# A change to a kernel

A Trainium2 kernel in raw Bass. Each change is traced through the code before it is run; then its result is given, and at the end why.

## The inputs

From the reference program:

~~~python
D_MODEL = 1024
BATCH = 1
SEQ = 512
DEPTH = 2
PLE_DIM = 256
ROPE_THETA = 500000.0
MAX_POS_OFFSET = 4096
A_HEAD_DIM = 64
A_HEADS = D_MODEL // (2 * A_HEAD_DIM)
A_ROT = A_HEAD_DIM // 4
A_PATTERNS = ((128, 1), (512, 4), (2048, 16))
B_HEADS = D_MODEL // 128
B_Q_LORA = 3 * D_MODEL // 8
B_KV_LORA = D_MODEL // 4
B_NOPE = 64
B_ROPE = 32
B_V = 64
C_HEAD_DIM = 64
C_HEADS = D_MODEL // (2 * C_HEAD_DIM)
C_ROT = C_HEAD_DIM // 4
D_FF = 256 * math.ceil(8 * D_MODEL / 3 / 256)
CONV_WIDTH = 3
Q_BLOCK = 128
LN_EPS = 1e-5
RMS_EPS = 1e-6
NEG_INF = -1e30
N_AB = (DEPTH + 1) // 2
N_C = DEPTH // 2
ALPHA = (2 * DEPTH) ** 0.25
BETA = (8 * DEPTH) ** -0.25
A_WIDTH = A_HEADS * A_HEAD_DIM
AB_IN = 3 * A_WIDTH + B_Q_LORA + B_KV_LORA + B_ROPE
AB_MIX = A_WIDTH + B_HEADS * B_V
C_QK = C_HEADS * 2 * C_HEAD_DIM
C_MIX = C_HEADS * 2 * C_HEAD_DIM
N_BRANCH = 4
BRANCH_WIDTH = D_MODEL // N_BRANCH
HEAD_DIM = 64
NSA_HEADS = BRANCH_WIDTH // HEAD_DIM
NSA_CMP_LEN = 32
def setup_inputs(seed=0):
    out = dict(first_inputs(seed))
    for name, value in second_inputs(seed + 1).items():
        if name != "x":
            out[name + "_2"] = value
    return out
def setup_inputs(seed=0):
    import zlib
    import numpy as np
    out = dict(_drawn_inputs(seed))
    spreads = {}
    factors = {'ab_q_norm': 8.0,
     'ab_kv_norm': 8.0,
     'c_subln': 8.0,
     'ffn_conv_b': 7.645,
     'cmp_pos_2': 5.358,
     'cmp_b1_2': 21.996,
     'cmp_b2_2': 8.0}
    for name, (base, spread) in spreads.items():
        noise = np.random.default_rng([zlib.crc32(name.encode()), seed]).standard_normal(out[name].shape)
        drawn = base * np.exp(spread * noise) if base else spread * noise
        out[name] = __import__('jax').numpy.asarray(drawn.astype(out[name].dtype))
    for name, factor in factors.items():
        out[name] = (out[name] * factor).astype(out[name].dtype)
    return out
~~~

## The kernel

This version passes the check below. Parts that the changes do not touch are left out, as marked.

~~~python
import math
from contextlib import ExitStack
import numpy as np
import concourse.bass as bass
from concourse import mybir
F32 = mybir.dt.float32
F32R = mybir.dt.float32r
BF16 = mybir.dt.bfloat16
I32 = mybir.dt.int32
ALU = mybir.AluOpType
ACT = mybir.ActivationFunctionType
AX_X = mybir.AxisListType.X
P = 128
S = 512
D = 1024
KD = D // P
ST = S // P
DEPTH = 2
HD = 64
A_HEADS = 8
B_HEADS, B_NOPE, B_ROPE, B_QK = 8, 64, 32, 96
# ... lines 22 to 33 left out
RING = 2
# ... lines 35 to 39 left out
        for key in keys:
            self.add(key)
    def add(self, key):
        assert key not in self.value, key
# ... lines 44 to 70 left out
BLOCKS = block_plan()
AT = {key: n for n, key in enumerate(BLOCKS)}
# ... lines 73 to 83 left out
TABS = {}
# ... lines 85 to 91 left out
NTABS = _at
# ... lines 93 to 97 left out
def weight_stream(a):
# ... lines 99 to 104 left out
    for n, key in enumerate(BLOCKS):
        kind, at = key[0], key[1:]
# ... lines 107 to 125 left out
        elif kind == "vC":
            half, i = divmod(at[0], 4)
# ... lines 128 to 132 left out
        elif kind in ("gate", "up"):
            put(n, _tile(a["ffn_w_" + kind][at[0]][:, P * at[1]:P * at[1] + P]))
        elif kind == "down":
            layer, half, i = at
# ... lines 137 to 205 left out
        for lo in range(0, P, width):
# ... lines 207 to 217 left out
def table_pack():
# ... lines 219 to 232 left out
    for lo in range(0, P, B_ROPE):
# ... lines 234 to 242 left out
    half = HD // 8
    inv = np.float32(ROPE_THETA) ** (-np.arange(half, dtype=np.float32) / np.float32(half))
    full = np.zeros(P, np.float32)
    for lo in (0, HD):
# ... lines 247 to 287 left out
def attention_units():
    units = [("A", j) for j in range(A_HEADS // 2)] + [("B", j) for j in range(B_HEADS // 2)]
# ... lines 290 to 296 left out
UNITS = attention_units()
# ... lines 298 to 307 left out
ROPES = rope_jobs()
ROPES_1 = len(ROPES) - 5 * DEPTH
ROPE_AT = {key: n for n, key in enumerate(ROPES)}
# ... lines 311 to 321 left out
def build(nc, dram, out):
    ctx = ExitStack()
    with ctx:
        def sb(name, shape, dt=F32):
# ... lines 326 to 341 left out
        work = sb("work", [P, 6, S])
# ... lines 343 to 358 left out
        banks = ctx.enter_context(nc.psum_tensor("bank", [P, 8, S], F32))
        psum = [banks[:, i, :] for i in range(8)]
# ... lines 361 to 371 left out
        def parts(name, kb, *shape, base=region_at):
            size = 4 * int(np.prod(shape))
            return [nc.alloc_sbuf_tensor_at(f"{name}_{part}", [P, *shape], F32R, offset=base + int(1024 * kb) + i * size)
                    for i, part in enumerate(("hi", "lo"))]
# ... lines 376 to 380 left out
        LATE_KB = REGION - (NTABS - TABS["cos2"]) / KB
        late = place(LATE_KB, NTABS - TABS["cos2"])
# ... lines 383 to 387 left out
        perm_a, perm_b = tab("perm_a", P), tab("perm_b", P)
# ... lines 389 to 401 left out
        qk_a = place(64, 8, S)
# ... lines 403 to 407 left out
        cos_a, sin_a = rope_a[:, 0, :], rope_a[:, 1, :]
        cos_b, sin_b = place(116, S), place(118, S)
        qk_c = place(64, 16, S)
        v_c = place(96, ST, KD * P)
        square = place(64, KD, S)
        hid_kb = 2 * KF
        hid = parts("hid", 32, KF, S)
# ... lines 415 to 417 left out
        square_sum, late_sum, drift, drift_sq = (place(120 + 2 * j, S) for j in range(4))
        square_late = place(0, 4, S)
        gained = parts("gained", 80, KD, S)
        p_in_t = place(40 + 2 * hid_kb, 2, S)
        p_parts = parts("p", 0, 2, S, base=prob_at)
        rope_parts = parts("rope", 4, 2, S, base=prob_at)
        sig_p = place(96, KD, S)
        kcvc = prob[:, 0, :]
        blocks_x = prob[:, 1:3, :].rearrange("p t (l n) -> p (t l) n", n=CMP_N)
        blocks = nc.alloc_sbuf_tensor_at("blocks", [P, CMP_LEN, 2, 2, CMP_N], F32R, offset=region_at + 32 * 1024)
        hid_sum = place(116.5, 2, 2 * CMP_N)
        pool_u, pool_a, pool_b = (place(32 + i * 2 * (PAD + S) / KB, 2, PAD + S) for i in range(3))
# ... lines 430 to 453 left out
        full = [sem(f"slot{i}_full") for i in range(RING)]
# ... lines 455 to 459 left out
        half_done, block_done = sem("half_done"), sem("block_done")
# ... lines 461 to 464 left out
        v_stored = sem("v_stored")
        rope_raw, rope_split, rope_perm, roped = sem("rope_raw"), sem("rope_split"), sem("rope_perm"), sem("roped")
        rope_freed, rope_sined = sem("rope_freed"), sem("rope_sined")
        lat_raw, qb_stored, kb_stored = sem("lat_raw"), sem("qb_stored"), sem("kb_stored")
        squared, summed, std_ready, normed = sem("squared"), sem("summed"), sem("std_ready"), sem("normed")
        scored, maxed, exped, scaled = sem("scored"), sem("maxed"), sem("exped"), sem("scaled")
# ... lines 471 to 489 left out
        T = {}
# ... lines 491 to 550 left out
        def done(key):
            return AT[key] + 1
# ... lines 553 to 555 left out
        def _(sp):
# ... lines 557 to 568 left out
            for n in range(len(BLOCKS) // RING * RING, len(BLOCKS)):
                sp.wait_ge(split_ready, 2 * (n - RING + 1))
                sp.dma_start(ring[:, n % RING, :], dram["weights"][n]).then_inc(full[n % RING], 16)
# ... lines 572 to 576 left out
        def _(pe):
            def half_of(n, h):
                pe.wait_ge(split_ready, 2 * n + (h + 1))
            def arrived(key, h=0):
                half_of(AT[key], h)
                return both(w_parts, np.s_[:, AT[key] % RING, :])
            def passes(bank, lhs, rhs, start, stop):
                pe.matmul(bank, lhs[0], rhs[0], start=start, stop=False, skip_group_check=True)
                pe.matmul(bank, lhs[0], rhs[1], start=False, stop=False, skip_group_check=True)
                return pe.matmul(bank, lhs[1], rhs[0], start=False, stop=stop, skip_group_check=True)
            def cols_of(pair, lo, n):
                return pair[0][:, lo:lo + n], pair[1][:, lo:lo + n]
            def project(key, bank, rhs, ready=None, halfway=None):
                w = arrived(key)
                for k in range(KD):
                    if k == KD // 2:
                        mm.then_inc(half_done, 1)
                        if halfway:
                            halfway()
                        arrived(key, 1)
                    if ready:
                        pe.wait_ge(parts_ready, T["parts"][ready + (k,)])
                    mm = passes(bank, cols_of(w, k * P, P), rhs(k), k == 0, k == KD - 1)
# ... lines 600 to 605 stand in the diff
                    half_of(first + h, 0)
                for k in range(KD):
                    if k == KD // 2:
                        for h in range(2):
                            half_of(first + h, 1)
                    pe.wait_ge(parts_ready, T["parts"][ready + (k,)])
                    for h in range(2):
                        mm = passes(two_banks[h], cols_of(w[h], k * P, P), moved(k), k == 0, k == KD - 1)
                        if k == KD - 3:
                            mm.then_inc(half_done, 1)
                        if k == KD - 1:
                            mm.then_inc(block_done, 1)
            def project_third(key, bank, part):
                w = arrived(key)
                for j in range(8 * part, 8 * part + 8):
                    k, p = divmod(j, 3)
                    if j == 12:
                        mm.then_inc(half_done, 1)
                        arrived(key, 1)
                    mm = pe.matmul(bank, cols_of(w, k * P, P)[p == 2], moved(k)[p == 1], start=(j == 0), stop=(j == 23),
# ... lines 626 to 641 stand in the diff
            def tokens_values(keys, lhs, banks, width, per, ready=None):
                for i, key in enumerate(keys):
                    w = arrived(key)
                    if ready:
                        pe.wait_ge(parts_ready, T["parts"][ready + (i * per + per - 1,)])
                    for j in range(per):
                        if j == per // 2:
                            mm.then_inc(half_done, 1)
                            arrived(key, 1)
                        for st in range(ST):
                            k = i * per + j
                            mm = passes(banks[st], cols_of(lhs(k), st * P, P), cols_of(w, j * width, width), k == 0,
                                        k == len(keys) * per - 1)
                    mm.then_inc(block_done, 1)
            def scores(u, i, q, k, extra, causal=False):
# ... lines 657 to 663 left out
                for more in extra(u):
                    for c in range(2):
                        o, lhs, rhs = more(at[c], u, c, i)
                        mm = pe.matmul(o, lhs, rhs, start=False, stop=True, skip_group_check=True)
                mm.then_inc(scored, 1)
            def heads_in_pairs(units, q, k, v, extra, causal=False, seed=None, between=None, last_rope=None,
# ... lines 670 to 695 left out
                for u, i in turns[:AHEAD]:
# ... lines 697 to 699 left out
                    if last_rope and i == 0:
                        turn_pairs(last_rope, perm_a, P)
                        pe.wait_ge(rope_freed, ROPE_AT[last_rope] + 1)
                if last_rope:
                    pe.wait_ge(roped, ROPE_AT[last_rope] + 1)
                if opened:
                    opened()
                for n, (u, i) in enumerate(turns):
# ... lines 708 to 718 left out
                    if between:
                        between(n)
                    if n >= 2:
                        u, h = halves[n // 2 - 1]
# ... lines 723 to 729 stand in the diff
                    if t == 0:
                        pe.wait_ge(pt_stored, TURN_AT[(u, ST - 1)] + 1)
                        pe.wait_ge(attended, g - 1)
                    mm = pe.matmul(psum[6 + g % 2], v(u, t), pt[:, g % 2, t, :], start=(t == 0), stop=(t == ST - 1),
                                   skip_group_check=True)
                    if t == ST - 1:
                        mm.then_inc(weighed, 1)
# ... lines 737 to 745 stand in the diff
                    t = TURN_AT[(u, i)]
                    pe.wait_ge(scaled, 2 * t + 2)
                    pe.wait_ge(pt_stored, t - 1)
# ... lines 749 to 754 stand in the diff
                    values(units[-1], i)
            def shift_of(i):
# ... lines 757 to 845 left out
            def per_layer(layer):
                for n in range(KD):
                    if n == 0:
                        pe.wait_ge(parts_ready, T["parts"][("p", layer)])
# ... lines 850 to 860 left out
            def mixer_a():
                tokens_values([("vA", i) for i in range(4)], moved, [psum[i][:] for i in range(4)], S, 2, ready=("x", 0))
                pe.wait_ge(inputs_in, 16 * N_INPUTS)
                for n in range(5):
                    if n < 4:
                        pe.wait_ge(v_stored, T["v"][("A", n)])
                    else:
                        pe.wait_ge(lat_raw, 1)
                    project(("lat", n), psum[n % 4][:], moved)
                w = arrived(("kpe", 0))
                pe.wait_ge(lat_raw, 2)
                for k in range(KD):
                    if k == 5:
                        arrived(("kpe", 0), 1)
                    mm = passes(psum[1][0:B_QK, :], cols_of(w, k * B_QK, B_QK), moved(k), k == 0, k == KD - 1)
# ... lines 876 to 882 stand in the diff
                        pe.wait_ge(rope_freed, ROPE_AT[("kpe",)] + 1)
                    else:
                        pe.wait_ge(lat_raw, 5 if t == 0 else t + 1)
                    turn_last = (lambda: turn_pairs(("qkA", t - 1), perm_a, P)) if t else (
                        lambda: turn_pairs(("kpe",), perm_b, B_QK))
                    project(("qkA", t), psum[t % 4][:], moved, halfway=turn_last)
# ... lines 889 to 891 left out
            def mixer_b():
                pe.wait_ge(parts_ready, T["parts"][("lat", 4)])
                for i in range(3):
                    w = arrived(("qup", i))
                    for c in range(2):
                        n = 2 * i + c
                        if n >= 4:
                            pe.wait_ge(attended, GROUP_AT[("A", n - 2)] + 1)
                        for k in range(3):
                            if 3 * c + k == 4:
                                mm.then_inc(half_done, 1)
# ... lines 903 to 908 left out
                for j in range(4):
                    if j == 2:
                        mm.then_inc(half_done, 1)
                        arrived(("kvk", 0), 1)
                    if j < 2:
                        pe.wait_ge(rope_freed, ROPE_AT[("qB", j)] + 1)
                    else:
                        pe.wait_ge(qb_stored, 2 * j - 2)
                    for k in range(2):
                        lo = j * 2 * P + k * P
                        mm = passes(psum[j][:], cols_of(w, lo, P), moved(3 + k), k == 0, k == 1)
                mm.then_inc(block_done, 1)
                pe.wait_ge(roped, ROPE_AT[("qB", 1)] + 1)
                pe.wait_ge(qb_stored, 8)
                tokens_values([("kvv", 0)], lambda k: moved(3 + k), [psum[4 + i][:] for i in range(4)], S, 2)
# ... lines 924 to 935 stand in the diff
                def k(u, c):
                    return qk_a[half(c), 4 + u[1], :] if u[0] == "A" else k_b[0:B_QK, 2 * u[1] + c, :]
# ... lines 938 to 951 stand in the diff
                        pe.wait_ge(rope_freed, ROPE_AT[("qkC", t - 4)] + 1)
                    if t == 1:
                        pe.wait_ge(v_stored, T["v"][("C", 7)])
                    project(("qkC", t), psum[t % 4][:], moved,
                            halfway=(lambda: turn_pairs(("qkC", t - 1), perm_a, P)) if t else None)
            def heads_c():
# ... lines 958 to 964 stand in the diff
                    mm = pe.matmul(psum[g][rows, :], ones[:, 0:32], square[:, n, :], start=True, stop=True)
                    if n % 4 == 3:
# ... lines 967 to 981 left out
            def compress(layer, i):
                if i == 0:
                    pe.wait_ge(parts_ready, T["parts"][("blocks", layer)])
                w = arrived(("w1", layer, i))
                for l in range(8):
                    if l == 4:
                        mm.then_inc(half_done, 1)
# ... lines 989 to 1083 left out
            def heads_second(layer):
                half = lambda c: slice(HD * c, HD * c + HD)
# ... lines 1086 to 1091 left out
                def gate_third(n):
                    t, part = divmod(n, 3)
# ... lines 1094 to 1114 left out
                heads_in_pairs([u for u in UNITS if len(u) == 3 and u[1] == layer], q, k, v, extra, causal=True, seed=seed,
                               between=gate_third, second=conv_read, opened=pools_read)
# ... lines 1117 to 1181 left out
        def _(act):
# ... lines 1183 to 1187 left out
            def raw(job, dst, src, scale=1.0, bias=None):
                if bias is None:
                    ins = act.activation(dst, src, ACT.Copy, scale=scale)
                else:
                    ins = act.activation(dst, src, ACT.Identity, bias=bias, scale=scale)
                ins.then_inc(rope_raw, 1)
            def raw_upper(job, src, scale=1.0):
                g = ROPE_AT[job]
                if g >= 2:
                    act.wait_ge(rope_perm, g - 1)
                act.activation(rope_parts[0][0:src.shape[0], g % 2, :], src, ACT.Copy, scale=scale).then_inc(rope_raw, 1)
            def upper(key, dst, src):
                act.activation(dst, src, ACT.Copy).then_inc(hi_ready, 1)
            def values(keys, blk, dst, src):
                act.wait_ge(block_done, done(blk))
                for i, _ in enumerate(keys):
                    act.activation(dst(i), src(i), ACT.Copy).then_inc(v_stored, 1)
            def deviation(key, bank, count, eps, buf):
                act.wait_ge(summed, T["summed"][key])
                act.activation(std[:, buf, :], bank[:], ACT.Sqrt, bias=eps, scale=1.0 / count).then_inc(std_ready, 1)
            def attention(units, causal=False, masked=False, between=None):
                turns = [(u, i) for u in units for i in range(ST)]
                def copy_turned(u, i):
                    t = TURN_AT[(u, i)]
                    act.wait_ge(turned, t + 1)
                    kt, lo = i + 1 if causal else ST, i % 2 * P
                    act.activation(pt_half[:, i // 2, :, 0:kt, lo:lo + P],
                                   banks[:, 4:6, 0:kt * P].rearrange("p c (k q) -> p c k q", k=kt),
                                   ACT.Copy).then_inc(pt_stored, 1)
                for n, (u, i) in enumerate(turns):
                    t = TURN_AT[(u, i)]
                    w = (i + 1) * P if causal else S
                    for c in range(2):
                        act.wait_ge(maxed, 2 * t + c + 1)
                        if c == 0 and t >= 2:
                            act.wait_ge(turned, t - 1)
                        p, at = prob[:, 2 * (t % 2) + c, 0:w], 2 * (t % 4) + c
                        act.activation(p, p if masked else psum[2 * (t % 2) + c][:, 0:w], ACT.Exp, bias=negmax[:, at:at + 1],
                                       scale=-1.0 if masked else 1.0, accum_out=rowsum[:, at:at + 1]).then_inc(exped, 1)
                    if between:
                        between(n)
                    if n:
                        copy_turned(*turns[n - 1])
                copy_turned(*turns[-1])
                if between:
                    between(len(turns) + 1)
            def attention_c(units):
                turns = [(u, i) for u in units for i in range(ST)]
                def copy_turned(u, i):
# ... lines 1237 to 1240 left out
                    act.activation(pt[:, g % 2, :, i * P:i * P + P], psum[4 + t % 2].rearrange("p (k q) -> p k q", k=ST),
                                   ACT.Copy).then_inc(pt_stored, 1)
                def finish(u):
                    g = GROUP_AT[u]
                    act.wait_ge(weighed, g + 1)
                    act.activation(mix[:, u[1], :], psum[6 + g % 2], ACT.Copy).then_inc(attended, 1)
                    act.activation(square[:, u[1], :], psum[6 + g % 2], ACT.Square).then_inc(squared, 1)
                act.activation(table_in[:, 0:1], col("eps_ln"), ACT.Exp)
                for n, (u, i) in enumerate(turns):
# ... lines 1250 to 1253 left out
                    for c in range(2):
                        act.wait_ge(maxed, 2 * t + c + 1)
# ... lines 1256 to 1261 stand in the diff
                for at in turns[-3:]:
                    copy_turned(*at)
                for u in units[-2:]:
# ... lines 1265 to 1268 left out
            def setup():
# ... lines 1270 to 1287 left out
                act.activation(angle[:, :, :], rest[:, :, :], ACT.Sin, scale=0.5).then_inc(setup_act, 1)
                act.wait_ge(setup_dve, SETUP["lam_sums"])
                act.activation(neg_lam[:, 2:4], neg_lam[:, 0:2], ACT.Exp).then_inc(setup_act, 1)
            def mixer_a():
                act.wait_ge(constants_bf, 3)
                for n in range(5):
                    act.wait_ge(block_done, done(("lat", n)))
                    act.activation(lat[:, n, :], psum[n % 4][:], ACT.Copy).then_inc(lat_raw, 1)
                    act.wait_ge(lat_raw, n + 1)
# ... lines 1297 to 1303 stand in the diff
                        deviation(("lat", 0), psum[6], Q_LORA, col("eps_rms"), 0)
                        deviation(("lat", 1), psum[7], KV_LORA, col("eps_rms"), 1)
            def mixer_b():
                act.wait_ge(block_done, done(("qup", 0)))
                for r in range(2):
                    raw_upper(("qB", r), psum[r][:], B_QK ** -0.5)
                for h in range(B_HEADS):
                    act.wait_ge(block_done, done(("qup", 1 + h // 4)))
                    bank = psum[2 + h // 2 if h < 4 else 4 + h // 2]
                    act.activation(q_b[0:B_NOPE, h, :], bank[HD * (h % 2):HD * (h % 2) + HD, :], ACT.Copy,
                                   scale=B_QK ** -0.5).then_inc(qb_stored, 1)
                act.wait_ge(block_done, done(("kvk", 0)))
                for h in range(B_HEADS):
                    act.activation(k_b[0:B_NOPE, h, :], psum[h // 2][HD * (h % 2):HD * (h % 2) + HD, :],
                                   ACT.Copy).then_inc(kb_stored, 1)
                values(range(4), ("kvv", 0), lambda i: v_ab[:, i, :], lambda i: psum[4 + i])
            def split_mix(layer, last, tiles):
                act.wait_ge(block_done, done(last))
# ... lines 1322 to 1324 left out
            def scaled_ahead(i):
                tiles = z_ffn if i % 2 else z
                act.wait_ge(block_done, done(("down", i // 2, 0, 0) if i % 2 else ("mixout", i // 2, 0)))
                if i % 2:
                    act.wait_ge(x_joined, i // 2 + 1)
                for n in range(direct(i), KD):
                    act.activation(tiles[:, n, :], x[:, n, :], ACT.Copy, scale=ALPHA).then_inc(prescaled, 1)
            def norm_squares(i):
                src = z_ffn if i % 2 else z
# ... lines 1334 to 1360 left out
            def feed_forward(i):
# ... lines 1362 to 1365 left out
                with act.Fori(0, KF // 2) as it:
                    for par in range(2):
# ... lines 1368 to 1370 left out
                        act.activation(conv_t[:, par, :], psum[par][:], ACT.Identity,
                                       scale=cols[:, bass.ds(2 * it + w1, 1)],
# ... lines 1373 to 1376 left out
                        act.activation(hid[0][:, 2 * it + par, :], gelu_t[:, par, :], ACT.Copy).then_inc(hid_hi, 1)
            def per_layer(layer):
                for n in range(KD):
                    act.wait_ge(block_done, done(("plegate", layer, n)))
# ... lines 1381 to 1385 left out
                if layer == 0:
                    act.wait_ge(parts_ready, T["parts"][("p", 0)])
# ... lines 1388 to 1391 left out
                else:
                    act.wait_ge(parts_ready, T["parts"][("p", 1)])
                    act.dma_start(late, dram["tables"][:, TABS["cos2"]:NTABS]).then_inc(late_in, 16)
# ... lines 1395 to 1408 stand in the diff
                attention_c([u for u in UNITS if u[0] == "C"])
                for g in range(2):
                    deviation(("C", g), psum[g], P, col("eps_ln"), g)
                split_mix(1, ("qkC", 15), range(C_HEADS))
            def gain(i, n):
# ... lines 1414 to 1417 left out
                if i < DEPTH:
                    act.activation(gained[0][:, n, :], x[:, n, :], ACT.Copy,
                                   scale=col("norm2_g", KD * i + n)).then_inc(hi_ready, 1)
# ... lines 1421 to 1428 left out
            def store(dst, src, func=ACT.Copy, **more):
                act.activation(dst, src, func, **more).then_inc(stored, 1)
            def project_second(layer):
                at = lambda key: act.wait_ge(block_done, done(key))
# ... lines 1433 to 1486 left out
                for g in range(4):
                    act.wait_ge(spread, 6 * layer + g + 3)
                    rows = slice(HD * (g % 2), HD * (g % 2) + HD)
                    store(mix[rows, 2 + g // 2, :], psum[4 + g][rows, :],
                          scale=col("pool_scale", 2 * layer + g // 2, rows))
# ... lines 1492 to 1533 left out
        def _(dve):
            linked = [0]
            def link(ins):
                linked[0] += 1
                ins.then_inc(link_dve, 1)
                dve.wait_ge(link_dve, linked[0])
            def rope_first(job, bank, tile, cos, scale=1.0):
                g, rows = ROPE_AT[job], tile.shape[0]
                hi, lo = (part[0:rows, g % 2, :] for part in rope_parts)
                dve.wait_ge(rope_raw, g + 1)
                dve.scalar_tensor_tensor(out=lo, in0=bank, scalar=scale, in1=hi.bitcast(F32), op0=ALU.mult,
# ... lines 1545 to 1553 stand in the diff
                dve.wait_ge(rope_freed, g + 1)
                for out, at in outs or [(tile, slice(0, rows))]:
                    ins = dve.tensor_tensor(out, bank[at], tile[at], ALU.add)
                ins.then_inc(roped, 1)
            def rope(job, tile, rows, cos, sin, n=S, outs=None):
                g = ROPE_AT[job]
                dve.wait_ge(rope_perm, g + 1)
                tmp = rope_tmp[0:rows, g % 2, 0:n]
                dve.tensor_tensor(tmp, psum[4 + g % 2][0:rows, 0:n], sin, ALU.mult)
# ... lines 1563 to 1565 left out
                ins.then_inc(roped, 1)
            def lower(key, pair, src):
                dve.wait_ge(hi_ready, T["parts"][key])
                dve.tensor_tensor(pair[1], src, pair[0].bitcast(F32), ALU.subtract).then_inc(parts_ready, 1)
# ... lines 1570 to 1574 left out
            def normalize(key, tiles, gains, buf, behind=None, first=None, bank=None):
# ... lines 1576 to 1580 left out
                for n, (dst, src) in enumerate(tiles):
                    if bank is not None and n >= 3:
                        dve.wait_ge(parts_ready, T["parts"][("h2", key[1], n - 3)])
# ... lines 1584 to 1589 left out
            def attention(units, evacuate, causal=False, masked=False, gate=None, first=()):
                turns = [(u, i) for u in units for i in range(ST)]
                def normalised(u, i):
                    t = TURN_AT[(u, i)]
                    at = 2 * (t % 4)
                    w = (i + 1) * P if causal else S
                    dve.wait_ge(exped, 2 * t + 2)
                    link(dve.reciprocal(rownorm[:, at:at + 2], rowsum[:, at:at + 2]))
                    for c in range(2):
                        p, by = prob[:, 2 * (t % 2) + c, 0:w], rownorm[:, at + c:at + c + 1]
                        g = gate(u, c, i) if gate else None
                        dve.tensor_scalar(p, p, by, g, ALU.mult, ALU.bypass if g is None else ALU.mult).then_inc(scaled, 1)
                def finish(u):
                    g = GROUP_AT[u]
                    dve.wait_ge(weighed, g + 1)
                    dve.tensor_copy(evacuate(u), out_bank(u)).then_inc(attended, 1)
                pending = [step if type(step) is tuple else (0, step) for step in first]
                for n, (u, i) in enumerate(turns):
                    t = TURN_AT[(u, i)]
                    w = (i + 1) * P if causal else S
                    b, at = 2 * (t % 2), 2 * (t % 4)
                    dve.wait_ge(scored, t + 1)
                    if masked:
                        if t >= 2:
                            dve.wait_ge(turned, t - 1)
                        for c in range(2):
                            dve.tensor_tensor_reduce(
                                out=prob[:, b + c, :], in0=psum[b + c], in1=log_count[:, i, :], scale=-1.0, scalar=3.0e38,
                                op0=ALU.add, op1=ALU.min, accum_out=negmax[:, at + c:at + c + 1]).then_inc(maxed, 1)
                    else:
                        dve.tensor_reduce(negmax[:, at:at + 2], banks[:, b:b + 2, 0:w], AX_X, ALU.max,
                                          negate=True).then_inc(maxed, 2)
                    if n:
                        normalised(*turns[n - 1])
                    before = units[max(n // ST - 1, 0)]
                    if i == 3 and n > ST and before[0] != "slc":
                        finish(before)
                    elif pending and pending[0][0] <= n:
                        pending.pop(0)[1]()
                normalised(*turns[-1])
                finish(units[-1])
                for _, step in pending:
                    step()
            def setup():
# ... lines 1634 to 1669 left out
                dve.tensor_copy(perm_r[:, 0, :], perm_a)
                dve.tensor_copy(perm_r[:, 1, :], perm_b)
                dve.tensor_copy(ident_bf[:], ident).then_inc(constants_bf, 1)
                dve.tensor_copy(tri_bf[:], masks_in[:, S:S + P]).then_inc(constants_bf, 1)
                dve.tensor_copy(cmp_bias_bf[:], masks_in[:, 0:S]).then_inc(constants_bf, 1)
                dve.wait_ge(constants_bf, 3)
# ... lines 1676 to 1682 stand in the diff
                        rope_second(("qkA", t - 1), qk_a[:, t - 1, :], sin_a)
                        steps[t - 1]()
                    rope_first(("qkA", t), psum[t % 4][:], qk_a[:, t, :], cos_a, HD ** -0.5 if t < 4 else 1.0)
            def mixer_b():
                for r in range(2):
                    rope_first(("qB", r), psum[r][:], q_rope[:, r, :], cos_b, B_QK ** -0.5)
                for r in range(2):
                    outs = [(q_b[B_NOPE:B_QK, 4 * r + c, :], slice(B_ROPE * c, B_ROPE * c + B_ROPE)) for c in range(4)]
                    rope_second(("qB", r), q_rope[:, r, :], sin_b, outs)
            def latent_norms():
                steps = []
                for j, (name, lo, hi) in enumerate((("q_norm", 0, 3), ("kv_norm", 3, 5))):
                    def invert(j=j):
                        dve.wait_ge(std_ready, T["std"][("lat", j)])
                        inverse(rstd[:, j, :], std[:, j, :], slice(0, P))
                    steps.append(invert)
                    for n in range(lo, hi):
                        def scale(n=n, j=j, gain=col(name, n - lo)):
                            dve.scalar_tensor_tensor(out=lat[:, n, :], in0=lat[:, n, :], scalar=gain,
                                                     in1=rstd[:, j, :], op0=ALU.mult, op1=ALU.mult).then_inc(normed, 1)
                        steps.append(scale)
                return steps
            def split_here(key, n, src):
                dve.tensor_copy(moving[0][:, n, :], src).then_inc(hi_ready, 1)
                lower(key, both(moving, np.s_[:, n, :]), src)
            def mixed_steps():
                def split(n):
                    dve.wait_ge(block_done, done(("kvv", 0)))
                    dve.wait_ge(attended, GROUP_AT[("A" if n < 4 else "B", n % 4)] + 1)
# ... lines 1712 to 1718 stand in the diff
                            dve.wait_ge(block_done, done(("qkA", 7)))
                            dve.wait_ge(normed, T["normed"][("lat", 4)])
                        split_here(("lat", n), n, lat[:, n, :])
                    steps.append(split)
                for j in range(B_HEADS // 2):
                    def spread(j=j):
                        dve.wait_ge(roped, ROPE_AT[("kpe",)] + 1)
# ... lines 1726 to 1732 left out
            def heads_ab(kind):
                if kind == "A":
                    dve.wait_ge(later_in, 16 * N_LATER)
                attention([u for u in UNITS if u[0] == kind], lambda u: mix[:, (0 if u[0] == "A" else 4) + u[1], :],
                          masked=kind == "A", first=latent_steps() if kind == "A" else mixed_steps())
# ... lines 1738 to 1747 left out
            def add_squares(i, n):
# ... lines 1749 to 1751 left out
                src = square_late[:, n - 4, :] if i % 2 and n >= 4 else psum[4 + n % 2][:]
# ... lines 1753 to 1807 left out
            def norm(i):
# ... lines 1809 to 1813 left out
                def lower_biased(n):
                    hi, lo = both(moving, np.s_[:, n, :])
# ... lines 1816 to 1845 left out
            def join_parts():
                for n in range(KD):
                    hi, lo = both(moving, np.s_[:, n, :])
# ... lines 1849 to 1876 left out
            def per_layer(layer):
                for n in range(KD):
                    dve.wait_ge(ple_sig, KD * layer + n + 1)
                    dve.wait_ge(block_done, done(("pleproj", layer, n // 4)))
# ... lines 1881 to 1887 left out
                if layer:
                    last_gained(0)
# ... lines 1890 to 1896 stand in the diff
            def heads_c():
                turns = [(u, i) for u in UNITS if u[0] == "C" for i in range(ST)]
# ... lines 1899 to 1911 left out
                for n, turn in enumerate(turns):
                    t = TURN_AT[turn]
                    dve.wait_ge(scored, t + 1)
# ... lines 1915 to 1925 stand in the diff
                blend(last)
                for g in range(2):
# ... lines 1928 to 1940 left out
            def lower_gained(i, n):
                hi, lo = both(gained, np.s_[:, n, :])
                dve.wait_ge(hi_ready, T["parts"][("gained", i, n)])
# ... lines 1944 to 1975 left out
            def project_second(layer):
# ... lines 1977 to 2012 left out
                hi, lo = decay_q1[:, :], mix[:, 6, :]
# ... lines 2014 to 2072 left out
            def convolution_steps(layer):
                steps = []
# ... lines 2075 to 2097 left out
            def merge(layer):
# ... lines 2099 to 2106 left out
                with dve.Fori(0, KD // 4) as it:
                    for d in range(4):
# ... lines 2109 to 2121 left out
                        hi, lo = both(acc, np.s_[:, 4 * it + d, :])
# ... lines 2123 to 2147 left out
        def _(pool):
# ... lines 2149 to 2186 left out
            def split_up_to(lo, hi):
                even = min(-(-lo // RING) * RING, hi)
                for n in range(lo, even):
                    split(n % RING, n, (16 * (n // RING) + 16, n - RING + 1))
                whole = max(hi // RING * RING, even)
                if whole > even:
                    split_blocks(even, whole)
                for n in range(whole, hi):
                    split(n % RING, n, (16 * (n // RING) + 16, n - RING + 1))
            for s in range(RING):
                split(s, s)
            at = RING
# ... lines 2199 to 2206 stand in the diff
                    n = AT[("w1", layer, i)]
                    split_up_to(at, n)
                    split_w1(n)
                    at = n + 1
            split_up_to(at, len(BLOCKS))
# ... lines 2212 to 2222 left out
~~~

## The check

Each version is built for the chip and then run in the instruction-level simulator with its race detector on. The run must end, and the outputs must be finite and agree with the reference within bounds. A version can fail by a data race, a semaphore race, a deadlock, NaN or inf, wrong values, a read of memory that it has not written, or a refusal by the build. The simulator fills memory that was never written with NaN and refuses most reads of bytes that still belong to an earlier tile. The race detector takes semaphore waits and drains, with what follows from them, as order. Queue order serves between TensorE's matmuls and transposes, except in the row-tile case below; on another engine it does not order a compute instruction's write after an earlier compute instruction's read, whatever the distance. It also counts as data races, when nothing orders them, two engines on one PSUM bank and 32-partition quadrant, reads included; two matmuls from different row tiles of one tiling mode into one bank and quadrant; and two Pool instructions in which different Q7 cores both read or both write the same 16 partitions, the cores being counted from each operand's start partition. A wait on an engine's compute instruction covers its earlier compute instructions. Most reads of SBUF or PSUM bytes last written under another tensor's name are refused, padding included.

## Change 1, to the kernel above

~~~diff
--- before.py
+++ after.py
@@ -600,6 +600,11 @@
                 mm.then_inc(block_done, 1)
             def moved(k):
                 return both(moving, np.s_[:, k, :])
+            def project_half(key, bank, rhs, h):
+                w = arrived(key, h)
+                for k in range(h * KD // 2, (h + 1) * KD // 2):
+                    mm = passes(bank, cols_of(w, k * P, P), rhs(k), k == 0, k == KD - 1)
+                mm.then_inc((half_done, block_done)[h], 1)
             def project_pair(first, two_banks, ready):
                 w = [both(w_parts, np.s_[:, (first + h) % RING, :]) for h in range(2)]
                 for h in range(2):
@@ -626,16 +631,18 @@
                                    skip_group_check=True)
                 if part == 2:
                     mm.then_inc(block_done, 1)
-            def turn_pairs(job, matrix, rows, raw=None, n=S):
+            def turn_pairs(job, matrix, rows, raw=None, n=S, late_bank=None):
                 g = ROPE_AT[job]
                 if g >= 2:
                     pe.wait_ge(roped, g - 1)
-                bank = psum[4 + g % 2][0:rows, 0:n]
+                bank = (psum[4 + g % 2] if late_bank is None else late_bank)[0:rows, 0:n]
                 if g >= ROPES_1:
                     pe.wait_ge(rope_raw, g + 1)
                     pe.matmul(bank, matrix[0:rows, 0:rows], raw, start=True, stop=True).then_inc(rope_perm, 1)
                     return
                 pe.wait_ge(rope_split, g + 1)
+                if late_bank is not None:
+                    pe.wait_ge(rope_freed, g + 1)
                 lhs = perm_r[0:rows, 0 if matrix is perm_a else 1, 0:rows]
                 pe.matmul(bank, lhs, rope_parts[0][0:rows, g % 2, :], start=True, stop=False)
                 pe.matmul(bank, lhs, rope_parts[1][0:rows, g % 2, :], start=False, stop=True).then_inc(rope_perm, 1)
@@ -723,7 +730,7 @@
                         values(u, h, tiles_of(h, n % 2))
                 u, h = halves[-1]
                 values(u, h, [*tiles_of(h, 0), *tiles_of(h, 1)])
-            def heads_blended(units, q, k, v):
+            def heads_blended(units, q, k, v, rhs):
                 turns = [(u, i) for u in units for i in range(ST)]
                 def values(u, t):
                     g = GROUP_AT[u]
@@ -737,9 +744,10 @@
                 for u, i in turns[:ST - 1]:
                     scores(u, i, q, k, lambda u: [])
                     if i == 0:
-                        turn_pairs(("qkC", 15), perm_a, P)
-                        pe.wait_ge(rope_freed, ROPE_AT[("qkC", 15)] + 1)
-                pe.wait_ge(roped, ROPE_AT[("qkC", 15)] + 1)
+                        turn_pairs(("qkC", 14), perm_a, P)
+                        pe.wait_ge(rope_freed, ROPE_AT[("qkC", 14)] + 1)
+                pe.wait_ge(roped, ROPE_AT[("qkC", 14)] + 1)
+                project_half(("qkC", 15), psum[7][:], rhs, 0)
                 for n, (u, i) in enumerate(turns):
                     if n + ST - 1 < len(turns):
                         scores(*turns[n + ST - 1], q, k, lambda u: [])
@@ -749,6 +757,12 @@
                     for kt in range(ST):
                         mm = pe.transpose(psum[4 + t % 2][:, kt * P:kt * P + P], blend_slot(t, 0)[:, kt * P:kt * P + P], ident)
                     mm.then_inc(turned, 1)
+                    if n == 0:
+                        project_half(("qkC", 15), psum[7][:], rhs, 1)
+                    elif n == 2:
+                        turn_pairs(("qkC", 15), perm_a, P, late_bank=psum[7])
+                    elif n == 2 * ST:
+                        pe.wait_ge(roped, ROPE_AT[("qkC", 15)] + 1)
                     if n >= ST:
                         values(turns[n - ST][0], i)
                 for i in range(ST):
@@ -876,7 +890,7 @@
                     if k == 5:
                         mm.then_inc(half_done, 1)
                 mm.then_inc(block_done, 1)
-                for t in range(8):
+                for t in range(7):
                     if t >= 4:
                         pe.wait_ge(rope_freed, ROPE_AT[("qkA", t - 4)] + 1)
                     elif t == 1:
@@ -924,12 +938,11 @@
             def heads_ab(kind):
                 if kind == "A":
                     pe.wait_ge(v_stored, T["v"][("A", 3)])
-                    pe.wait_ge(roped, ROPE_AT[("qkA", 6)] + 1)
+                    pe.wait_ge(roped, ROPE_AT[("qkA", 5)] + 1)
                     pe.wait_ge(constants_bf, 3)
                 else:
                     pe.wait_ge(kb_stored, 8)
                     pe.wait_ge(kpe_spread, B_HEADS // 2)
-                    pe.wait_ge(v_stored, T["v"][("B", 3)])
                 half = lambda c: slice(HD * c, HD * c + HD)
                 def q(u, c):
                     return qk_a[half(c), u[1], :] if u[0] == "A" else q_b[0:B_QK, 2 * u[1] + c, :]
@@ -938,14 +951,27 @@
                 def v(u, t, c):
                     lo = HD * (2 * u[1] + c)
                     return v_ab[:, t, lo:lo + HD]
+                def opened():
+                    if kind == "A":
+                        project_half(("qkA", 7), psum[7][:], moved, 0)
+                    else:
+                        pe.wait_ge(v_stored, T["v"][("B", 3)])
+                def last_keys(n):
+                    if n == 0:
+                        project_half(("qkA", 7), psum[7][:], moved, 1)
+                    elif n == 2:
+                        turn_pairs(("qkA", 7), perm_a, P, late_bank=psum[7])
+                    elif n == 5:
+                        pe.wait_ge(roped, ROPE_AT[("qkA", 7)] + 1)
                 heads_in_pairs([u for u in UNITS if u[0] == kind], q, k, v, lambda u: [],
-                               last_rope=("qkA", 7) if kind == "A" else None)
+                               last_rope=("qkA", 6) if kind == "A" else None, opened=opened,
+                               between=last_keys if kind == "A" else None)
             def mixer_c():
                 for half in range(2):
                     pe.wait_ge(x_ple, KD)
                     tokens_values([("vC", 4 * half + i) for i in range(4)], moved,
                                   [psum[4 * half + i][:] for i in range(4)], S, 2, ready=("x", 1))
-                for t in range(16):
+                for t in range(15):
                     if t < 4:
                         pe.wait_ge(v_stored, T["v"][("C", t)])
                     else:
@@ -958,7 +984,8 @@
                 pe.wait_ge(roped, ROPE_AT[("qkC", 13)] + 1)
                 half = lambda c: slice(HD * c, HD * c + HD)
                 heads_blended([u for u in UNITS if u[0] == "C"], lambda u, c: qk_c[half(c), u[1], :],
-                              lambda u, c: qk_c[half(c), 8 + u[1], :], lambda u, t: v_c[:, t, u[1] * P:u[1] * P + P])
+                              lambda u, c: qk_c[half(c), 8 + u[1], :], lambda u, t: v_c[:, t, u[1] * P:u[1] * P + P],
+                              moved)
                 for n in range(C_HEADS):
                     g, rows = n // 4, slice(32 * (n % 4), 32 * (n % 4) + 32)
                     pe.wait_ge(squared, T["squared"][("C", n)])
@@ -1256,6 +1283,9 @@
                         at = 2 * (t % 4) + c
                         act.activation(blend_slot(t, c), psum[2 * (t % 2) + c], ACT.Exp, bias=negmax[:, at:at + 1],
                                        accum_out=rowsum[:, at:at + 1]).then_inc(exped, 1)
+                    if n == 2:
+                        act.wait_ge(block_done, done(("qkC", 15)))
+                        raw_upper(("qkC", 15), psum[7][:])
                     if i == 3 and n > 2 * ST:
                         finish(units[n // ST - 2])
                 act.activation(table_in[:, 1:2], col("eps_ln"), ACT.Sqrt)
@@ -1297,7 +1327,7 @@
                     act.activation(lat_square[:, n, :], lat[:, n, :], ACT.Square).then_inc(squared, 1)
                 act.wait_ge(block_done, done(("kpe", 0)))
                 raw_upper(("kpe",), psum[1][0:B_QK, :])
-                for t in range(8):
+                for t in range(7):
                     act.wait_ge(block_done, done(("qkA", t)))
                     raw_upper(("qkA", t), psum[t % 4][:], HD ** -0.5 if t < 4 else 1.0)
                     if t == 0:
@@ -1395,14 +1425,18 @@
             def heads_ab(kind):
                 if kind == "A":
                     act.activation(table_in[:, 0:1], col("eps_ln"), ACT.Exp)
-                attention([u for u in UNITS if u[0] == kind], masked=kind == "A")
+                def last_keys(n):
+                    if n == 2:
+                        act.wait_ge(block_done, done(("qkA", 7)))
+                        raw_upper(("qkA", 7), psum[7][:])
+                attention([u for u in UNITS if u[0] == kind], masked=kind == "A", between=last_keys if kind == "A" else None)
             def mixer_c():
                 for half in range(2):
                     act.wait_ge(block_done, done(("vC", 4 * half + 3)))
                     for st in range(ST):
                         act.activation(v_c[:, st, S * half:S * half + S], psum[4 * half + st][:],
                                        ACT.Copy).then_inc(v_stored, 1)
-                for t in range(16):
+                for t in range(15):
                     act.wait_ge(block_done, done(("qkC", t)))
                     raw_upper(("qkC", t), psum[t % 4][:], HD ** -0.5 if t < 8 else 1.0)
             def heads_c():
@@ -1545,9 +1579,9 @@
                                          op1=ALU.subtract).then_inc(rope_split, 1)
                 dve.scalar_tensor_tensor(out=tile, in0=bank, scalar=scale, in1=cos, op0=ALU.mult,
                                          op1=ALU.mult).then_inc(rope_freed, 1)
-            def rope_second(job, tile, sin, outs=None):
+            def rope_second(job, tile, sin, outs=None, late_bank=None):
                 g, rows = ROPE_AT[job], tile.shape[0]
-                bank = psum[4 + g % 2][0:rows, :]
+                bank = (psum[4 + g % 2] if late_bank is None else late_bank)[0:rows, :]
                 dve.wait_ge(rope_perm, g + 1)
                 dve.tensor_tensor(bank, bank, sin, ALU.mult).then_inc(rope_sined, 1)
                 dve.wait_ge(rope_sined, g + 1)
@@ -1676,7 +1710,7 @@
             def mixer_a():
                 rope_first(("kpe",), psum[1][0:B_QK, :], kpe[0:B_QK, :], cos_b[0:B_QK, :])
                 steps = latent_norms()
-                for t in range(8):
+                for t in range(7):
                     if t == 0:
                         rope_second(("kpe",), kpe[0:B_QK, :], sin_b[0:B_QK, :])
                     else:
@@ -1712,7 +1746,9 @@
                     split_here(("mix", 0, n), n, mix[:, n, :])
                 return [(0 if n < 4 else ST * (n - 3) + 4, lambda n=n: split(n)) for n in range(KD)]
             def latent_steps():
-                steps = [lambda: rope_second(("qkA", 7), qk_a[:, 7, :], sin_a)]
+                steps = [(0, lambda: rope_second(("qkA", 6), qk_a[:, 6, :], sin_a)), (1, latent_norms()[6]),
+                         (2, lambda: rope_first(("qkA", 7), psum[7][:], qk_a[:, 7, :], cos_a)),
+                         (4, lambda: rope_second(("qkA", 7), qk_a[:, 7, :], sin_a, late_bank=psum[7]))]
                 for n in range(5):
                     def split(n=n):
                         if n == 0:
@@ -1890,7 +1926,7 @@
                 for n in range(KD if layer == 0 else 0):
                     lower(("x", 1, n), both(moving, np.s_[:, n, :]), x[:, n, :])
             def mixer_c():
-                for t in range(16):
+                for t in range(15):
                     if t:
                         rope_second(("qkC", t - 1), qk_c[:, t - 1, :], sin_a)
                     rope_first(("qkC", t), psum[t % 4][:], qk_c[:, t, :], cos_a, HD ** -0.5 if t < 8 else 1.0)
@@ -1915,11 +1951,15 @@
                     dve.tensor_reduce(negmax[:, 2 * (t % 4):2 * (t % 4) + 2], banks[:, 2 * (t % 2):2 * (t % 2) + 2, :], AX_X, ALU.max,
                                       negate=True).then_inc(maxed, 2)
                     if n == 0:
-                        rope_second(("qkC", 15), qk_c[:, 15, :], sin_a)
+                        rope_second(("qkC", 14), qk_c[:, 14, :], sin_a)
                     if n >= 2:
                         blend(n - 2)
                     if n >= 1:
                         invert(n - 1)
+                    if n == 2:
+                        rope_first(("qkC", 15), psum[7][:], qk_c[:, 15, :], cos_a)
+                    elif n == 4:
+                        rope_second(("qkC", 15), qk_c[:, 15, :], sin_a, late_bank=psum[7])
                 last = len(turns) - 1
                 blend(last - 1)
                 invert(last)
@@ -2199,8 +2239,9 @@
             for key, between in ((("gate", 0, 0), lambda: recentre(0)), (("pleproj", 0, 0), lambda: recentre(1)),
                                  (("mixout", 1, 0), lambda: scale_first([u for u in UNITS if u[0] == "C"])),
                                  (("gate", 1, 0), lambda: recentre(2)), (("pleproj", 1, 0), lambda: recentre(3))):
-                split_up_to(at, AT[key] + RING)
-                at = AT[key] + RING
+                ahead = 1 if key[0] == "mixout" else RING
+                split_up_to(at, AT[key] + ahead)
+                at = AT[key] + ahead
                 between()
             for layer in range(DEPTH):
                 for i in range(4):
~~~

### Trace

1. Hunks in order.
- PE gains `project_half` (half a weight block into one bank; `half_done` or `block_done`).
- `turn_pairs` gains `late_bank`, with a `rope_freed` wait.
- `heads_blended` ropes ("qkC", 14) at its start and runs ("qkC", 15) in psum[7] at n = 0, 2 and 8.
- PE `mixer_a` stops at t = 6.
- PE `heads_ab`: `roped` wait lowered to qkA 5; the v_stored B wait moves into `opened`; `opened` and `last_keys` handle qkA 7 in psum[7].
- PE `mixer_c` stops at 14, and `moved` is passed to the heads.
- ACT: `raw_upper` for the last job moves to n == 2 of both attentions; the loops shorten to 7 and 15.
- DVE: `rope_second` gains `late_bank`; the loops shorten; `latent_steps` gets four timed steps; `heads_c` gets steps at n = 0, 2 and 4.
- Pool splits one block past ("mixout", 1, 0) before `scale_first`, not RING = 2.

2. Are all latent norm steps still run? The list is invert, 3 scales, invert, 2 scales, which is 7 entries. The old loop ran steps[0..6] at t = 1..7; the new one runs steps[0..5]. `(1, latent_norms()[6])` supplies the last, with `n=n, j=j` bound as defaults. The split's wait on `T["normed"][("lat", 4)]` is met at n = 1, before any split.

3. When do the DVE pending steps run in A? One is popped per n: n=0 rope_second(6); n=1 norm; n=2 rope_first(7); n=3 none (4 > 3); n=4 rope_second(7); splits from n=5. The first split overwrites `moving` after `dve.wait_ge(block_done, done(("qkA", 7)))`, which covers PE's late reads of `moved`.

4. Banks at A's opening. qkA 6 lands in psum[2]. Turn 0 scores use psum[0] and [1] (qkA 4 and 5, covered by the `roped` wait on qkA 5). Turn 1 uses psum[2] and [3], after `rope_freed` for qkA 6. These agree.

5. psum[7] in A: ACT's `deviation(("lat", 1), psum[7], ...)` reads it. DVE waits std_ready for it in steps[4], at t = 5, and PE opens only after `roped` of qkA 6, later in DVE order. Values for unit 1, g = 1, come with `halves[2]` at n = 6, after the `roped` wait at n = 5. The psum[6 + g % 2] choice for A is in a left-out line. No conflict appears in the printed lines.

6. Deadlock in A? ACT n=2 needs block_done(qkA 7), given at PE between(0). DVE n=2 needs that raw. PE between(2) needs rope_freed, given at DVE n=2. DVE n=4 needs rope_perm from PE between(2), which needs `scaled` of turn 2, issued at DVE n=3. The chain runs forward.

7. What memory does the late rope use? `rope_parts = parts("rope", 4, 2, S, base=prob_at)`. Each part is 4*2*512 = 4096 bytes: hi at prob_at + 4..8 KiB, lo at +8..12 KiB. `prob` is indexed by `2 * (t % 2) + c`, so slots 0..3 of 2 KiB. The declarations of `prob` and `prob_at` are left out; if prob starts at prob_at, as the name says, hi is exactly slots 2 and 3, those of odd turns. The old order fits this: rope_second(qkA 7), waiting on rope_perm, ran at DVE n=0, before turn 1 touched slots 2 and 3.

8. Run A with that overlay. Turn 1: DVE writes prob[:, 2:4] at n=1, ACT exponentiates them, DVE scales them in `normalised` at n=2 (waiting only `exped` 4), and PE transposes them after `scaled`. ACT at n=2 waits for `maxed` 5 and 6, `turned` 1 (turn 0 only), block_done(qkA 7) (given at PE between(0), before turn 1's transposes) and `rope_perm` g-1 (an earlier job). It then writes rope_parts[0][:, g % 2, :], which is slot 2 or 3. Does any of these waits cover DVE's scaling of turn 1? `maxed` 6 is incremented before `normalised(*turns[n - 1])` in DVE's order, so no. Does one cover PE's turn 1 transposes? That needs `turned` 2 or a later PE increment; none does. ACT's write is unordered against DVE's read and write and PE's read.

9. The other side of A. At n=3 DVE writes `out=prob[:, b + c, :]` with b = 2, both slots, before `normalised(turn 2)` gives the `scaled` that lets PE reach between(2). PE's `matmul(bank, lhs, rope_parts[0]...)` comes after it, so the hi part is already overwritten by masked scores of turn 3. This is met on every schedule, but after step 8's accesses.

10. The same in C. `blend_slot` is left out; `work` has 6 slots and turned copies lag three turns, which suggests 2*(t%3)+c in 12 KiB, the span that rope_parts ends at. Then turn 1's exponentials sit under hi while ACT writes it at n=2, and DVE's blend(1) reads them only at n=3. That rests on unseen lines; A comes first anyway.

11. The remaining places. In C, psum[7] first takes values for g odd at n = 8, after the `roped` wait at n == 2*ST. qkC 15's key serves unit 7 only, far later. qkC 14 uses psum[2], freed before turn 1's scores. The A side scale stays 1.0 for t = 7 and for job 15, both keys. For v_stored B, the wait in `opened` precedes any values. Pool: `ahead = 1` keeps `at` consistent. Its purpose is to avoid waiting on ("qkC", 15) before `scale_first`, since a split of block n waits for n - RING + 1 blocks to be done; ("mixout", 1, 1) would need mixout 0's neighbour, which follows the late block.

12. Weighing. Control flow, banks and counts hold. The late rope puts its hi part into the scratch that the odd turns' probabilities occupy. First met is ACT's write of the rope hi part at n=2 against DVE's scaling and PE's transposes of turn 1, with no wait between them; the refused or wrong read at PE's turn_pairs comes after. The residual doubt is the left-out placement of `prob`. The forecast is a data race.

Verdict before the run: it fails with a data race (chance of passing: 17 in 100).

### Result

The version failed with a data race.

~~~text
RaceCondition: Single-core race (core 0)
WRITE(rope_hi_57) without proper synchronization with prior op READ(work) which is PE instruction #470, but this WRITE is only synchronized with PE instructions through #467.
Prior Instruction I-678 :  PE Matmult wait:S[scaled]>=3 out=[dt.float32@bank_set+2048:[[4096, 128], [1, 128]]] in=[dt.float32@tabs_set:[[512, 128], [1, 128]], dt.float32@work_set+1024:[[3072, 128], [1, 128]]] start_tensor_calc=True stop_tensor_calc=True is_transpose=True tile_size=(128, 128) tile_position=(0, 0) 
Current Instruction I-10142 : ACT Activation wait:S[rope_perm]>=7 out=[dt.float32r@rope_hi_57_set:[[1024, 128], [1, 512]]] in=[dt.float32@bank_set+3584:[[4096, 128], [1, 512]], 0, 1, 0] func=ActivationFunctionType.Copy  update:S[rope_raw]++1
~~~

## Trying a fix

Step 8 found it: ACT's late `raw_upper` (`rope_perm` >= 7, job 8) writes `rope_hi_57` over `work` +1024, slot 2, which PE #470 transposes; ACT is ordered only through #467. Late halves need idle F32R bytes: `moving` is free after `block_done`, likewise covering step 10.

~~~diff
--- before.py
+++ after.py
@@ -422,4 +422,8 @@
         p_parts = parts("p", 0, 2, S, base=prob_at)
         rope_parts = parts("rope", 4, 2, S, base=prob_at)
+        def rope_halves(job, rows):
+            late = job in (("qkA", 7), ("qkC", 15))
+            pair, at = (moving, 0) if late else (rope_parts, ROPE_AT[job] % 2)
+            return [part[0:rows, at, :] for part in pair]
         sig_p = place(96, KD, S)
         kcvc = prob[:, 0, :]
@@ -645,6 +649,7 @@
                     pe.wait_ge(rope_freed, g + 1)
                 lhs = perm_r[0:rows, 0 if matrix is perm_a else 1, 0:rows]
-                pe.matmul(bank, lhs, rope_parts[0][0:rows, g % 2, :], start=True, stop=False)
-                pe.matmul(bank, lhs, rope_parts[1][0:rows, g % 2, :], start=False, stop=True).then_inc(rope_perm, 1)
+                hi, lo = rope_halves(job, rows)
+                pe.matmul(bank, lhs, hi, start=True, stop=False)
+                pe.matmul(bank, lhs, lo, start=False, stop=True).then_inc(rope_perm, 1)
             def tokens_values(keys, lhs, banks, width, per, ready=None):
                 for i, key in enumerate(keys):
@@ -1223,5 +1228,5 @@
                 if g >= 2:
                     act.wait_ge(rope_perm, g - 1)
-                act.activation(rope_parts[0][0:src.shape[0], g % 2, :], src, ACT.Copy, scale=scale).then_inc(rope_raw, 1)
+                act.activation(rope_halves(job, src.shape[0])[0], src, ACT.Copy, scale=scale).then_inc(rope_raw, 1)
             def upper(key, dst, src):
                 act.activation(dst, src, ACT.Copy).then_inc(hi_ready, 1)
@@ -1574,5 +1579,5 @@
             def rope_first(job, bank, tile, cos, scale=1.0):
                 g, rows = ROPE_AT[job], tile.shape[0]
-                hi, lo = (part[0:rows, g % 2, :] for part in rope_parts)
+                hi, lo = rope_halves(job, rows)
                 dve.wait_ge(rope_raw, g + 1)
                 dve.scalar_tensor_tensor(out=lo, in0=bank, scalar=scale, in1=hi.bitcast(F32), op0=ALU.mult,
~~~

ACT writes tile 0 of `moving` only after `block_done` of the late projection, its last reader. In A the latent splits reuse that tile from n=5, after `rope_second` has waited for `rope_perm`; in C `split_mix` comes after the heads. No bytes and no semaphore counts are added. What remains is a second fault in C or on the late bank, hidden until now, and the left-out placement of `moving`; a pass is more likely than not. Chance of passing: 76 in 100.

The patched version passed the check.

The check found no race, refusal or wrong value in the patched version, but it was not run on a chip. The patch cures the fault: the late halves leave the probabilities' scratch, and the late projections stay inside the heads, so no part of the change is given up. The placement of `moving` was a guess at left-out lines. A and C were not tested apart. The printed lines show no other place to mend.

## Why change 1 failed

The Trainium skill's architecture overview says engines run in parallel and meet only through semaphores, so ACT needs a wait that covers PE's turn 1 transposes, such as `turned` 2, before it reuses turn 1's bytes. That wait alone would not keep the hi part from turn 3's write. Before the change, `rope_second` for qkA 7 waited `rope_perm` at DVE n = 0, ahead of turn 1's masked write.

A chip would likely be harmed (not run): DVE's turn 3 write also precedes the `scaled` that likely gates PE's late `turn_pairs`.

The trace in hindsight. The trace's forecast was right, and step 8 decided it. The DVE pair that step 8 also named is not in the message, though no printed wait orders it. One clause of step 11 is wrong: a split of block n waits for n - RING + 1 blocks, so ("mixout", 1, 1) would need the block just before ("mixout", 1, 0). By the purpose that step gives, that is the late block ("qkC", 15) itself, not one that follows it; the verdict does not rest on it. The message bears out the overlap that step 7 guessed: the read of slot 2 of `work`, which starts at byte 4096, meets hi with g % 2 = 0. The exact value of prob_at is not printed. Step 9's overwrite rests partly on left-out transposes before `between(n)`; the patched version lacks it, since the late halves now lie in `moving`. Step 10's `blend_slot` overlap in C stays a guess; the patch moves those halves too. Steps 5 and 11 used left-out bank and block orders. Step 1 is inexact: the first half of ("qkC", 15) is projected before the loop and n = 8 holds only the wait on `roped`; and with `ahead = 1` the last block that Pool splits before `scale_first` is ("mixout", 1, 0) itself, not one past it.

To carry over. When a job is moved from before a loop into it, check every scratch buffer it uses, not only its PSUM bank, for byte overlap with what the loop's turns hold until the job's last read. Find the order that covers each earlier reader and writer of those bytes, and the order that holds the loop's next write until that last read.
